# Conditioned attention and convolution layer followed by routed mixture of experts

A Trainium2 kernel in raw Bass, and a series of changes to it. Each change is traced through the code, then its result is given.

The kernel runs five engine queues in one block, and explicit semaphores order everything between them. After the attention, convolution and routing phases, 32 experts are processed as 16 pairs, expert `j` beside expert `j + HALF`, with weights in a ring of three slots that SP refills. For each pair Pool gathers token rows, TensorE transposes them into PSUM banks 0 and 1, `gate_up` writes banks 2 and 3, `turn` transposes the hidden rows into banks 4 and 5, and `down` writes banks 6 and 7. ScalarE evacuates the transposes and applies Silu, VectorE forms the hidden product and the scaled output, and Pool scatters it. Token slots come from one-hot matmuls in `slot_table`; the second table goes to bank 5, where `overflow_slots` reads it and raises `flag_ready` for the optional extra blocks.

## The inputs

The reference program's inputs, by name, type and shape:

~~~text
x: float32 [1, 512, 1024]
c: float32 [1, 1024]
w_ada: float32 [1, 1024, 6144]
b_ada: float32 [1, 6144]
w_in: float32 [1, 1024, 3072]
conv_w: float32 [1, 3, 512]
w_out: float32 [1, 1024, 1024]
ln1_g: float32 [1, 1024]
ln1_b: float32 [1, 1024]
w_router_group: float32 [1, 1024, 4]
b_router_group: float32 [1, 4]
w_router_expert: float32 [1, 1024, 32]
b_router_expert: float32 [1, 32]
w_gate: float32 [1, 32, 1024, 256]
w_up: float32 [1, 32, 1024, 256]
w_down: float32 [1, 32, 256, 1024]
ln2_g: float32 [1, 1024]
ln2_b: float32 [1, 1024]
~~~

## The kernel

This version passes the check below. Parts that the changes do not touch are left out, as marked.

~~~python
from contextlib import ExitStack
import concourse.bass as bass
from concourse import mybir
F32 = mybir.dt.float32
BF16 = mybir.dt.bfloat16
I32 = mybir.dt.int32
U32 = mybir.dt.uint32
ALU = mybir.AluOpType
ACT = mybir.ActivationFunctionType
AX = mybir.AxisListType.X
P = 128
D = 1024
T = 512
KC = D // P
TC = T // P
DA = 512
HD = 64
NH = DA // HD
NF = DA // P
CONV_W = 3
NG, EPG = 4, 8
NE = NG * EPG
FE = 256
NADA = 6
EPS = 1e-5
ALPHA = 2.0 ** 0.25
BIG = 1e30
GPAD = 8
NR = GPAD + NE
SLOTS = 64
HALF = NE // 2
NPAIR = NE // 2
NOVB = 16
NOVP = NOVB // 2
NCOL = NPAIR + NOVP
RING = 3
LAST0 = (NPAIR + RING - 1) // RING
SKIP = 4096
CW = 256
W_BUFS, ADA_BUFS = 2, 3
NADACH = NADA * D // CW
ADA1 = 2 * D // CW
COLS = [(0, 2), (2, 2), (4, 2), (6, 2)]
GRP = 6
Q, K_, V_, CB, CC, CX = (n * DA // CW for n in range(6))
W_ORDER = [K_ + 1, V_, V_ + 1, CC, CX, CB, CC + 1, CX + 1, CB + 1]
TURNS = "WW" + 9 * "A" + "W" + 3 * "A" + "W" + 3 * "A" + 2 * "W" + "A" + 3 * "W"
def stage_order():
    cols = {"W": iter([("w", w) for w in W_ORDER]), "A": iter([("ada", i) for i in range(ADA1, NADACH)])}
    return [next(cols[turn]) for turn in TURNS]
SEQ = stage_order()
assert len(SEQ) == len(W_ORDER) + NADACH - ADA1
CONV_OUT = [(kind, f) for g in range(2) for kind in ("cc", "cx", "cb") for f in (2 * g, 2 * g + 1)]
NOWHERE = 1024
OVT = 256
QROW = {3: 0, 2: 512, 0: 896, 1: 1024}
KROW = {0: 0, 1: 512, 3: 896, 2: 1024}
ZW = 1280
NPH = NH // 2
def layer_kernel(nc, x, c, w_ada, b_ada, w_in, conv_w, w_out, ln1_g, ln1_b, w_router_group,
# ... lines 61 to 63 left out
    with ctx:
        base = (nc.sbuf_base + 31) // 32 * 32
        def at(name, shape, off, dt=F32):
            return nc.alloc_sbuf_tensor_at(name, shape, dt, offset=base + off)
        def sem(name):
            return ctx.enter_context(nc.semaphore(name))
        KB = 1024
        EXP_B = 24 * KB
# ... lines 72 to 111 left out
        def sm(name, shape, dt=F32):
            n = 1
            for s in shape[1:]:
                n *= s
            o = small[0]
            small[0] += (n * (2 if dt == BF16 else 4) + 31) // 32 * 32
            return at(name, shape, o, dt)
# ... lines 119 to 148 left out
        def rtm(name, shape, dt=F32):
            n = 1
            for s in shape[1:]:
                n *= s
            o = rt[0]
            rt[0] += n * (2 if dt == BF16 else 4)
            assert rt[0] <= REST + 28 * KB
            return at(name, shape, o, dt)
# ... lines 157 to 163 left out
        rowhot = rtm("rowhot", [P, 8, P], BF16)
        oh_t = at("oh_t", [P, 2, TC, NE], rt[0] - 2 * 8 * P)
        colhot = rtm("colhot", [P, 8, 3, NPAIR], BF16)
        colhot_ov = rtm("colhot_ov", [P, 8, 3, NOVP], BF16)
        mb = rtm("mb", [P, TC, NE], BF16)
        cum = [rtm(f"cum{n}", [P, 16 + NE]) for n in range(2)]
        g4 = rtm("g4", [P, 2, TC, NG])
        sc = rtm("sc", [P, 20, 2, TC])
        ps = ctx.enter_context(nc.psum_tensor("ps", [P, 8, 512], F32))
        flat = ps.rearrange("p b n -> p (b n)")
        h2_dram = nc.dram_tensor("h2_dram", [T, D], F32, kind="Internal").ap()
        y_dram = nc.dram_tensor("y_dram", [2 * T, D], F32, kind="Internal").ap()
        ld_c, ld_b24, ld_cw, ld_br1, ld_g1, ld_b1, ld_wr, ld_br, ld_wo, ld_g2 = (
            sem(n) for n in ("ld_c", "ld_b24", "ld_cw", "ld_br1", "ld_g1", "ld_b1", "ld_wr", "ld_br", "ld_wo", "ld_g2"))
        ld_w = [sem(f"ld_w{n}") for n in range(W_BUFS)]
        ld_ada_rest = [sem(f"ld_ada_rest{n}") for n in range(ADA_BUFS)]
        ld_ada = [[sem(f"ld_ada{c}{h}") for h in range(2)] for c in range(len(COLS))]
        ld_x, ld_first = ([sem(f"{n}{c}") for c in range(len(COLS))] for n in ("ld_x", "ld_first"))
        ld_gu = [[sem(f"ld_gu{u}{e}") for e in range(2)] for u in range(RING)]
        ld_dn = [[sem(f"ld_dn{u}{e}") for e in range(2)] for u in range(RING)]
        ld_y = [[sem(f"ld_y{i}{k}") for k in range(2)] for i in range(TC)]
        st_h2 = [sem(f"st_h2{n}") for n in range(2)]
        gathered = [sem(f"gathered{u}") for u in range(RING)]
        ov_gathered, xg_clear = sem("ov_gathered"), sem("xg_clear")
        scattered = [sem(f"scattered{u}") for u in range(RING)]
        ov_ld = sem("ov_ld")
        st_out = sem("st_out")
        fills, consts = sem("fills"), sem("consts")
        exp_c, cs_ready = sem("exp_c"), sem("cs_ready")
        ada_done, cols_done = sem("ada_done"), sem("cols_done")
        cw_done, cw_ev = sem("cw_done"), sem("cw_ev")
        xt_done, xt_ev, ht_done = sem("xt_done"), sem("xt_ev"), sem("ht_done")
        proj_done, proj_ev = sem("proj_done"), sem("proj_ev")
        conv_done, conv_ev = sem("conv_done"), sem("conv_ev")
        z_done, stay_done, take_done = sem("z_done"), sem("stay_done"), sem("take_done")
        stay_masked, take_masked, scan_done = sem("stay_masked"), sem("take_masked"), sem("scan_done")
        prob_done, probt_done, probt_ev = sem("prob_done"), sem("probt_done"), sem("probt_ev")
        av_done, av_ev = sem("av_done"), sem("av_ev")
        row_done, row_ev, rows_ready, scaled = sem("row_done"), sem("row_ev"), sem("rows_ready"), sem("scaled")
        out_done, mixg_done, var_done, rstd_done = sem("out_done"), sem("mixg_done"), sem("var_done"), sem("rstd_done")
        h2_done, h2t_done, h2t_ev, logit_done = sem("h2_done"), sem("h2t_done"), sem("h2t_ev"), sem("logit_done")
        gsub_done, gexp_done, esub_done, eexp_done = sem("gsub_done"), sem("gexp_done"), sem("esub_done"), sem("eexp_done")
        mb_done, pos_done, hot_done, tab_done, slots_ready = (
            sem("mb_done"), sem("pos_done"), sem("hot_done"), sem("tab_done"), sem("slots_ready"))
        flag_ready = sem("flag_ready")
        pads = sem("pads")
        shift_done, normed = sem("shift_done"), sem("normed")
# ... lines 211 to 217 left out
        def wait(eng, s, n):
            if not isinstance(n, int) or n > 0:
                eng.wait_ge(s, n)
        def w_cols(i):
            return slice(i * CW, (i + 1) * CW)
        def acc_of(i):
            return acc_rows[:, w_cols(i - ADA1)]
        def conv_before(kind, f):
            return CONV_OUT.index((kind, f)) + 1
        ROW_BANK = (0, 1, 2, 3, 0, 1, 6, 7)
        PROJ_USED = [8, 12, 16]
        w_at = {("w", w): n for n, w in enumerate(W_ORDER)}
        def stage_of(what):
            if what[0] == "w":
                n = w_at[what]
                return w_stage[n % W_BUFS], ld_w[n % W_BUFS], n // W_BUFS
            n = what[1] - ADA1
            return ada_stage[n % ADA_BUFS], ld_ada_rest[n % ADA_BUFS], n // ADA_BUFS
        def landed(eng, what):
            buf, ld, before_it = stage_of(what)
            eng.wait_ge(ld, 16 * (before_it + 1))
            return buf
        def released(eng, what):
            if what[0] == "ada":
                eng.wait_ge(ada_done, len(COLS) + what[1] - ADA1 + 1)
            elif w_at[what] < 3:
                eng.wait_ge(proj_done, PROJ_USED[w_at[what]])
            else:
                eng.wait_ge(conv_done, 2 * (w_at[what] - 2))
        def by_channel(rows_in):
            return rows_in.rearrange("t (p k) -> t k p", k=KC)
        def zbank(h):
            return flat[:, (h % 2) * 1536:(h % 2) * 1536 + ZW]
        def expert_weights(which, ex):
            w = which[0, bass.ds(ex, 1)]
            return w
        block = ctx.enter_context(nc.Block())
        @block.sync
        def _(sp):
            def load_x(c):
                k, m = COLS[c]
                sp.dma_start(xs[:, :, k * P:(k + m) * P], x[0].rearrange("(i p) n -> p i n", p=P)[:, :, k * P:(k + m) * P]
                             ).then_inc(ld_x[c], 16)
            def load_cols(c):
                k, m = COLS[c]
                rows = w_ada[0].rearrange("(p k) n -> p k n", k=KC)
                for half in range(2):
                    ks = slice(half * KC // 2, (half + 1) * KC // 2)
                    for s in range(2):
                        sp.dma_start(ada_in[c][:, ks, s], rows[:, ks, s * D + k * P:s * D + (k + m) * P]
                                     ).then_inc(ld_ada[c][half], 16)
            def load_first(c):
                k, m = COLS[c]
                sp.dma_start(w_first[:, k:k + m], w_in[0].rearrange("(k p) n -> p k n", p=P)[:, k:k + m, 0:GRP * P]
                             ).then_inc(ld_first[c], 16)
# ... lines 273 to 284 left out
            for what in SEQ:
# ... lines 286 to 293 left out
                src = w_ada[0].rearrange("(p k) n -> p k n", k=KC) if kind == "ada" else \
                    w_in[0].rearrange("(k p) n -> p k n", p=P)
                sp.dma_start(buf[:], src[:, :, w_cols(i)]).then_inc(ld, 16)
            sp.wait_ge(ada_done, len(COLS) + NADACH - ADA1 - 1)
            sp.dma_start(w_r[:, :, 0:NG], w_router_group[0].rearrange("(p k) g -> p k g", k=KC)).then_inc(ld_wr, 16)
# ... lines 299 to 301 left out
            sp.dma_start(wo[:], w_out[0].rearrange("(k p) n -> p k n", p=P)).then_inc(ld_wo, 16)
            def load_gu(u, e, ex):
                for g, w in enumerate((w_gate, w_up)):
                    src = w[0, bass.ds(ex, 1)].rearrange("o (p k) f -> p (o k) f", k=KC)
                    sp.dma_start(w_gu[u][e][:, g], src).then_inc(ld_gu[u][e], 16)
            def load_dn(u, e, ex):
                src = w_down[0, bass.ds(ex, 1)].rearrange("o (a p) n -> p (o a) n", p=P)
                sp.dma_start(w_dn[u][e][:], src).then_inc(ld_dn[u][e], 16)
            sp.wait_ge(row_done, 6)
            sp.wait_ge(ada_done, len(COLS) + NADACH - ADA1)
            for j in range(RING):
                if j == 1:
                    sp.wait_ge(av_done, NH // 2)
                    sp.wait_ge(conv_ev, len(CONV_OUT))
                if j == 2:
                    sp.wait_ge(out_done, 2 * TC)
                for e in range(2):
                    if (j, e) == (2, 1):
                        sp.wait_ge(logit_done, TC)
                    load_gu(j, e, j + e * HALF)
                    if (j, e) == (2, 1):
                        for n in range(2):
                            sp.wait_ge(st_h2[n], 32)
                    if (j, e) != (0, 1):
                        load_dn(j, e, j + e * HALF)
            sp.wait_ge(row_done, 8)
            load_dn(0, 1, HALF)
            def refill(i, u, first=False):
                j3 = RING * i - RING + u
                sp.wait_ge(gu_done, 2 * j3 + 1)
                load_gu(u, 0, RING * i + u)
                if not first:
                    sp.wait_ge(dn_done, 2 * j3)
                    load_dn((u - 1) % RING, 1, RING * i + u - 1 + HALF)
                sp.wait_ge(gu_done, 2 * j3 + 2)
                load_gu(u, 1, RING * i + u + HALF)
                sp.wait_ge(dn_done, 2 * j3 + 1)
                load_dn(u, 0, RING * i + u)
            for u in range(RING):
                refill(1, u, first=u == 0)
            with sp.Fori(2, NPAIR // RING) as i:
                for u in range(RING):
                    refill(i, u)
            refill(NPAIR // RING, 0)
            sp.wait_ge(dn_done, NE - 2 * RING)
            load_dn(0, 1, NPAIR - 1 + HALF)
            sp.wait_ge(flag_ready, 1)
            more = sp.value_load(flag[0:1, 0:1], min_val=0, max_val=NOVB)
            with sp.If(more > 0):
                with sp.Fori(0, NOVP) as j:
                    sp.wait_ge(dn_done, NE + 2 * j)
                    for e in range(2):
                        ex = sp.value_load(blk_exp[0:1, bass.ds(j + e * NOVP, 1)], min_val=0, max_val=NE - 1)
                        for g, w in enumerate((w_gate, w_up)):
                            sp.dma_start(w_gu[0][e][:, g], w[0, bass.ds(ex, 1)].rearrange("o (p k) f -> p (o k) f", k=KC)
                                         ).then_inc(ov_ld, 16)
                        sp.dma_start(w_dn[0][e][:], w_down[0, bass.ds(ex, 1)].rearrange("o (a p) n -> p (o a) n", p=P)
                                     ).then_inc(ov_ld, 16)
                sp.wait_ge(scattered[0], 16 * (LAST0 + NOVP))
            sp.wait_ge(dn_done, NE - 3)
            sp.dma_start(g2r[:], ln2_g[0].partition_broadcast(P)).then_inc(ld_g2, 16)
# ... lines 363 to 381 left out
        def _(pool):
# ... lines 383 to 392 left out
            g.iota(highv[:], [[0, 2], [2 * P, TC]], base=0, channel_multiplier=0, allow_small_or_imprecise_dtypes=True)
            pool.wait_ge(fills, 5)
            g.affine_select(out=ident[:], in_=ident[:], compare_op=ALU.not_equal, fill=1.0, base=0,
                            pattern=[[-1, P]], channel_multiplier=1).then_inc(consts, 1)
            g.affine_select(out=before[:], in_=ones_b[:], compare_op=ALU.is_gt, fill=0.0, base=0,
                            pattern=[[1, P]], channel_multiplier=-1)
            g.memset(block_end[:], 0.0).then_inc(consts, 1)
            pool.wait_ge(consts, 2)
            for i in range(TC):
                end = QROW[i] + (i + 1) * P
                g.memset(block_end[:, end - 1:end], 1.0).then_inc(consts, 1)
            pool.wait_ge(ada_done, len(COLS))
            for n in range(2):
                g.memset(stay[n][:, ZW:ZW + 1], 1.0).then_inc(consts, 1)
            def mask(t, fill, done):
                d = t[:, P:ZW].rearrange("p (j t) -> p j t", t=3 * P)[:, :, 2 * P:]
                g.affine_select(out=d, in_=d, compare_op=ALU.is_gt, fill=fill, base=0,
                                pattern=[[0, 3], [-1, P]], channel_multiplier=1).then_inc(done, 1)
                d = t[:, QROW[0]:QROW[0] + P]
                g.affine_select(out=d, in_=d, compare_op=ALU.is_gt, fill=fill, base=0,
                                pattern=[[-1, P]], channel_multiplier=1).then_inc(done, 1)
            for h in range(NH):
                pool.wait_ge(stay_done, h + 1)
                mask(stay[h % 2], 1.0, stay_masked)
                pool.wait_ge(take_done, h + 1)
                mask(prob[h % 2], 0.0, take_masked)
            pool.wait_ge(rows_ready, 1)
            g.tensor_scalar(g1r[:], g1r[:], ALPHA, None, ALU.mult).then_inc(scaled, 1)
            g.tensor_scalar(b1r[:], b1r[:], ALPHA, None, ALU.mult).then_inc(scaled, 1)
            def inv_std(n):
                pool.wait_ge(var_done, n + 1)
                g.tensor_tensor(rstd[:, n:n + 1], var_e[:, n:n + 1], mh[:], ALU.pow).then_inc(rstd_done, 1)
            def x1_rows(i):
                pool.wait_ge(scaled, 2)
                pool.wait_ge(normed, i + 1)
                g.tensor_tensor(xs[:, i], xs[:, i], g1r[:], ALU.mult).then_inc(pool_did, 1)
                pool.wait_ge(pool_did, i + 1)
                g.tensor_tensor(xs[:, i], xs[:, i], b1r[:], ALU.add).then_inc(x1_done, 1)
            def gather(j, buf, sem_done):
                g.indirect_dma_start(out=buf[:], out_offset=None, in_=h2_dram,
                                     in_offset=bass.IndirectOffsetOnAxis(ap=slot_tok[:, j:j + 1], axis=0),
                                     bounds_check=T - 1, oob_is_err=False).then_inc(sem_done, 16)
            def scatter(j, buf, sem_done):
                g.indirect_dma_start(out=y_dram, out_offset=bass.IndirectOffsetOnAxis(ap=slot_row[:, j:j + 1], axis=0),
                                     in_=buf[:], in_offset=None,
                                     bounds_check=2 * T - 1, oob_is_err=False).then_inc(sem_done, 16)
            def inv_std_shift(n):
                inv_std(n)
                pool.wait_ge(rstd_done, n + 1)
                g.tensor_tensor(shift_n[:, n:n + 1], neg_mean[:, n:n + 1], rstd[:, n:n + 1], ALU.mult).then_inc(shift_done, 1)
            for i in range(TC):
                inv_std_shift(i)
                if i < TC - 1:
                    x1_rows(i)
            pool.wait_ge(out_done, 2 * TC)
            g.memset(xg[0][:], 0.0).then_inc(xg_clear, 1)
            pool.wait_ge(mixg_done, 2 * TC)
            g.memset(xg[1][:], 0.0).then_inc(xg_clear, 1)
            pool.wait_ge(slots_ready, 1)
            for n in range(2):
                pool.wait_ge(st_h2[n], 32)
            for j in range(RING):
                if j == 2:
                    x1_rows(TC - 1)
                    pool.wait_ge(x1_done, TC)
                    g.memset(xg[2][:], 0.0).then_inc(xg_clear, 1)
                pool.wait_ge(xg_clear, j + 1)
                gather(j, xg[j], gathered[j])
            for j in range(NPAIR):
                u = j % RING
                if j + RING < NPAIR:
                    pool.wait_ge(xe_done, j + 1)
                    gather(j + RING, xg[u], gathered[u])
                pool.wait_ge(y_ev, 2 * j + 2)
                scatter(j, ysb[u], scattered[u])
            pool.wait_ge(flag_ready, 1)
            more = pool.value_load(flag[0:1, 0:1], min_val=0, max_val=NOVB)
            with pool.If(more > 0):
                pool.wait_ge(xe_done, NPAIR)
                for j in range(NOVP):
                    pool.wait_ge(xe_done, NPAIR + j)
                    gather(NPAIR + j, xg[0], ov_gathered)
                    pool.wait_ge(y_ev, NE + 2 * j + 2)
                    scatter(NPAIR + j, ysb[0], scattered[0])
            inv_std(TC)
            inv_std_shift(TC + 1)
            pool.wait_ge(divided, 1)
            g.tensor_tensor(xs[:, 1], xs[:, 1], g2r[:], ALU.mult).then_inc(pool_did, 1)
            inv_std(TC + 2)
            inv_std(TC + 3)
            pool.wait_ge(pool_did, TC + 1)
            g.tensor_tensor(xs[:, 1], xs[:, 1], bb2r[:], ALU.add).then_inc(fin_done[1], 1)
        @block.scalar
        def _(act):
# ... lines 487 to 498 left out
            for n in range(16):
                act.wait_ge(proj_done, n + 1)
                src = ps[:, n % 8]
                if n < 4:
                    s.mul(qT[:, n], src, HD ** -0.5).then_inc(proj_ev, 1)
                elif n < 8:
                    s.copy(kT[:, n - 4], src).then_inc(proj_ev, 1)
                else:
                    half, i = divmod(n - 8, TC)
                    s.copy(v[:, i, w_cols(half)], src[:, 0:CW]).then_inc(proj_ev, 1)
            def sigmoids(h):
                act.wait_ge(z_done, h // 2 + 1)
                if h >= 2:
                    act.wait_ge(prob_done, h - 1)
                s.activation(stay[h % 2][:, 0:ZW], zbank(h), ACT.Sigmoid, scale=-1.0).then_inc(stay_done, 1)
                if h >= 2:
                    act.wait_ge(probt_done, h - 1)
                s.activation(prob[h % 2][:], zbank(h), ACT.Sigmoid).then_inc(take_done, 1)
# ... lines 517 to 524 left out
            def probs_out(h):
                act.wait_ge(probt_done, h + 1)
                if h >= 2:
                    act.wait_ge(av_done, h // 2)
                s.copy(probT[h % 2][:], zbank(h)).then_inc(probt_ev, 1)
            def av_out(p):
                act.wait_ge(av_done, p + 1)
                s.copy(mixT[:, p], ps[:, 7]).then_inc(av_ev, 1)
# ... lines 533 to 545 left out
            def row_out(r):
                act.wait_ge(row_done, r + 1)
                dst = (gate1r, b2r, a2r, gate2r)[r // 2]
                s.copy(dst[:, (r % 2) * 512:(r % 2 + 1) * 512], ps[:, ROW_BANK[r]]).then_inc(row_ev, 1)
            act.wait_ge(conv_done, len(CONV_OUT))
            for r in range(6):
                row_out(r)
            def store_h2(i):
                act.dma_start(h2_dram.rearrange("(i p) n -> i p n", p=P)[i], h2p[i % 2][:]).then_inc(st_h2[i % 2], 16)
            def normal(i):
                act.wait_ge(shift_done, i + 1)
                s.activation(xs[:, i], xs[:, i], ACT.Identity, scale=rstd[:, i:i + 1], bias=shift_n[:, i:i + 1]
                             ).then_inc(normed, 1)
# ... lines 559 to 568 left out
            for half in range(2):
                ks = slice(half * KC // 2, (half + 1) * KC // 2)
                act.wait_ge(h2t_done, TC + half)
                act.wait_ge(logit_done, TC - 1)
                s.copy(h2T[:, ks].rearrange("p k t -> p (k t)"), flat[:, half * 512:(half + 1) * 512]).then_inc(h2t_ev, 1)
            normal(TC - 1)
            act.wait_ge(gsub_done, 1)
# ... lines 576 to 580 left out
            def xe_copy(j, u):
                act.wait_ge(xe_done, j + 1)
                if not isinstance(j, int) or j >= RING:
                    act.wait_ge(gu_done, 2 * j - 2 * RING + 2)
                s.copy(xT[u].rearrange("p k t -> p (k t)"), flat[:, 0:D]).then_inc(xe_ev, 1)
            def hid_t(y, e):
                act.wait_ge(tr_done, y + 1)
                if not isinstance(y, int) or y >= 2:
                    act.wait_ge(dn_done, y - 1)
                s.copy(hidT[e][:], ps[:, 4 + e, 0:P]).then_inc(tr_ev, 1)
            def silu(y, e):
                act.wait_ge(gu_done, y + 1)
                if not isinstance(y, int) or y >= 2:
                    act.wait_ge(hid_done, y - 1)
                s.activation(silu_sb[e][:], ps[:, 2 + e, 0:P], ACT.Silu).then_inc(silu_done, 1)
            def pair(i, u, first=False, last=False):
                j = RING * i + u
                if not first:
                    hid_t(2 * j - 1, 1)
                silu(2 * j, 0)
                hid_t(2 * j, 0)
                silu(2 * j + 1, 1)
                if not last:
                    xe_copy(j + 1, (u + 1) % RING)
            act.wait_ge(xe_half, 1)
            s.copy(xT[0][:, 0:KC // 2].rearrange("p k t -> p (k t)"), flat[:, 0:512]).then_inc(xe_half_ev, 1)
            act.wait_ge(xe_done, 1)
            s.copy(xT[0][:, KC // 2:].rearrange("p k t -> p (k t)"), flat[:, 512:D]).then_inc(xe_ev, 1)
            for u in range(RING):
                pair(0, u, first=u == 0)
# ... lines 611 to 614 left out
            hid_t(NE - 1, 1)
            act.wait_ge(flag_ready, 1)
            more = act.value_load(flag[0:1, 0:1], min_val=0, max_val=NOVB)
            with act.If(more > 0):
                with act.Fori(0, NOVP) as j:
                    act.wait_ge(xe_done, NPAIR + j + 1)
                    s.copy(xT[0].rearrange("p k t -> p (k t)"), flat[:, 0:D]).then_inc(xe_ev, 1)
                    for e in range(2):
                        act.wait_ge(gu_done, NE + 2 * j + e + 1)
                        s.activation(silu_sb[e][:], ps[:, 2 + e, 0:P], ACT.Silu).then_inc(silu_done, 1)
                        act.wait_ge(tr_done, NE + 2 * j + e + 1)
# ... lines 626 to 632 left out
        def _(dve):
            w = nc.vector
            count = [0]
            def did(ins):
                count[0] += 1
                ins.then_inc(dve_did, 1)
            def settle():
                dve.wait_ge(dve_did, count[0])
            def link(ins):
                did(ins)
                settle()
# ... lines 644 to 680 left out
            w.tensor_copy(b_cols[:, 0], shift_b).then_inc(cw_ev, 1)
            w.tensor_scalar(b_cols[:, 1], scale_b, 1.0, None, ALU.add).then_inc(cw_ev, 1)
            dve.wait_ge(cw_ev, 3)
            for c in range(len(COLS)):
# ... lines 685 to 718 left out
            for p in range(NPH):
# ... lines 720 to 724 left out
                for i in ada_in_pair[p]:
                    ada(i)
            dve.wait_ge(row_ev, 6)
            dve.wait_ge(ld_g1, 16)
            dve.wait_ge(ld_b1, 16)
# ... lines 730 to 735 left out
            def moments(n):
                settle()
                link(w.bn_aggr(mv[:, n], bn[:]))
                if n < TC + 2:
                    did(w.tensor_scalar(neg_mean[:, n:n + 1], mv[:, n, 0:1], -1.0, None, ALU.mult))
                w.tensor_scalar(var_e[:, n:n + 1], mv[:, n, 1:2], EPS, None, ALU.add).then_inc(var_done, 1)
            for i in range(TC):
                wait(dve, h2_done, i)
# ... lines 744 to 804 left out
            MO = T // SLOTS - 1
            def pick(dst, per_expert):
                link(w.tensor_tensor(oh_t[:], oh[:], per_expert, ALU.mult))
                link(w.tensor_reduce(dst, oh_t[:], AX, ALU.add))
            def column_hot(hot, col, n):
                colb = kc8(col).unsqueeze(2).to_broadcast([P, 8, n])
                link(w.tensor_tensor(hot[:, :, 2], colb, iota[:, 0:n].unsqueeze(1).to_broadcast([P, 8, n]), ALU.is_equal))
                for part, vals in enumerate((lowv, highv)):
                    did(w.tensor_tensor(hot[:, :, part], hot[:, :, 2], kc8(vals[:]).unsqueeze(2).to_broadcast([P, 8, n]),
                                        ALU.mult))
            def row_hot(row):
                return w.tensor_tensor(rowhot[:], kc8(row).unsqueeze(2).to_broadcast([P, 8, P]),
                                       iota[:].unsqueeze(1).to_broadcast([P, 8, P]), ALU.is_equal)
            def slots_of(tab, first, n):
                ta, tb = lem.rearrange("p c e -> p (c e)")[:, 0:n], lem.rearrange("p c e -> p (c e)")[:, n:2 * n]
                link(w.tensor_scalar(ta, tab[:, 2], -1.0, -float(SKIP), ALU.add, ALU.mult))
                link(w.tensor_tensor(tb, tab[:, 0], ta, ALU.add))
                link(w.tensor_tensor(slot_row[:, first:first + n], tab[:, 1], tb, ALU.add))
                return w.tensor_scalar(slot_tok[:, first:first + n], slot_row[:, first:first + n], 1, None,
                                       ALU.logical_shift_right)
# ... lines 825 to 833 left out
            link(w.scalar_tensor_tensor(out=rowv, in0=beyond, scalar=float(NOWHERE), in1=rowv, op0=ALU.mult, op1=ALU.add))
            row_hot(rowv).then_inc(hot_done, 1)
            w.tensor_tensor(g4[:, 0], lg[:, :, 0:NG], g_top[:, :, 0:1].to_broadcast([P, TC, NG]), ALU.subtract
                            ).then_inc(gsub_done, 1)
# ... lines 838 to 846 left out
            def blocks_beyond(dst, count, n, least):
                over_m = ot[:, 0:n * MO].rearrange("p (e m) -> p e m", m=MO)
                link(w.tensor_tensor(over_m, count.unsqueeze(2).to_broadcast([P, n, MO]),
                                     iota[:, 1:MO + 1].unsqueeze(1).to_broadcast([P, n, MO]), least))
                link(w.tensor_reduce(dst, over_m, AX, ALU.add))
# ... lines 852 to 875 left out
            for half in range(2):
                b3 = oh_t[:].rearrange("p k c e -> p (k c) e")
                link(w.tensor_tensor(b3, incl.unsqueeze(1).to_broadcast([P, 8, NE]),
                                     iota[:, 8 * half:8 * half + 8].unsqueeze(2).to_broadcast([P, 8, NE]), ALU.is_le))
                link(w.tensor_reduce(sc[:, 15 + half].rearrange("p k c -> p (k c)"), b3, AX, ALU.add))
            link(w.tensor_scalar(blk_exp[:], sc[:, 15:17].rearrange("p n k c -> p (n k c)"), float(NE - 1), None, ALU.min))
            column_hot(colhot_ov, colo, NOVP)
            settle()
            row_hot(rowv).then_inc(hot_done, 1)
            def overflow_slots():
                dve.wait_ge(tab_done, 2)
                link(slots_of(ps[:, 5, OVT:OVT + 3 * NOVP].rearrange("p (s n) -> p s n", s=3), NPAIR, NOVP))
                w.tensor_copy(flag[:], incl[:, NE - 1:NE]).then_inc(flag_ready, 1)
                dve.wait_ge(flag_ready, 1)
            def hidden(y, e):
                dve.wait_ge(silu_done, y + 1)
                if not isinstance(y, int) or y >= 2:
                    dve.wait_ge(tr_done, y - 1)
                w.tensor_tensor(hid[e][:], ps[:, 2 + e, P:2 * P], silu_sb[e][:], ALU.mult).then_inc(hid_done, 1)
            def y_out(y, e, u, i=0):
                dve.wait_ge(dn_done, y + 1)
                if e == 0 and (not isinstance(i, int) or i > 0):
                    dve.wait_ge(scattered[u], 16 * i)
                for b in range(2):
                    ins = w.tensor_tensor(ysb[u][e * HD:(e + 1) * HD, b * 512:(b + 1) * 512],
                                          ps[b * HD:(b + 1) * HD, 6 + e, :],
                                          gate2r[b * HD:(b + 1) * HD, b * 512:(b + 1) * 512], ALU.mult)
                ins.then_inc(y_ev, 1)
            def pair(i, u, first=False):
                j = RING * i + u
                hidden(2 * j, 0)
                if first:
                    overflow_slots()
                else:
                    y_out(2 * j - 1, 1, (u - 1) % RING)
                hidden(2 * j + 1, 1)
                y_out(2 * j, 0, u, i)
            dve.wait_ge(row_ev, 8)
            for u in range(RING):
                pair(0, u, first=u == 0)
            with dve.Fori(1, NPAIR // RING) as i:
                for u in range(RING):
                    pair(i, u)
            dve.wait_ge(xe_done, NPAIR - 2)
            for i in range(1, TC):
                for k in range(2):
                    w.tensor_scalar(diag[:, i - 1, k], ident[:], wk[:, k, i:i + 1], None, ALU.mult).then_inc(diag_done, 1)
            pair(NPAIR // RING, 0)
            y_out(NE - 1, 1, 0)
            more = dve.value_load(flag[0:1, 0:1], min_val=0, max_val=NOVB)
            with dve.If(more > 0):
                with dve.Fori(0, NOVP) as j:
                    dve.wait_ge(scattered[0], 16 * LAST0 + 16 * j)
                    for e in range(2):
# ... lines 930 to 936 left out
                        ins.then_inc(y_ev, 1)
            def statistics(i, src):
                for n in range(2):
                    did(w.bn_stats(bn[:, n], src[:, n * 512:(n + 1) * 512]))
                moments(TC + i)
            def centre(i, src):
                settle()
                w.scalar_tensor_tensor(out=xs[:, i], in0=src, scalar=mv[:, TC + i, 0:1], in1=g2r[:],
                                       op0=ALU.subtract, op1=ALU.mult).then_inc(centred, 1)
            def finish(i, cols):
                dve.wait_ge(rstd_done, TC + i + 1)
                w.scalar_tensor_tensor(out=xs[:, i, cols], in0=xs[:, i, cols], scalar=rstd[:, TC + i:TC + i + 1],
                                       in1=bb2r[:, cols], op0=ALU.mult, op1=ALU.add).then_inc(fin_done[i], 1)
            def tile_sum(i):
                dve.wait_ge(summed, 2 * i)
                return flat[:, (i - 1) * D:i * D]
# ... lines 953 to 973 left out
        def _(pe):
# ... lines 975 to 990 left out
            def turn_x(k):
                if k > 0:
                    pe.wait_ge(xt_ev, k)
                for i in range(TC):
                    ins = t.transpose(ps[:, GRP, i * P:(i + 1) * P], xs[:, i, k * P:(k + 1) * P], ident[:])
                ins.then_inc(xt_done, 1)
            def project_first(k, tiles):
                pe.wait_ge(ht_done, k + 1)
                for n in tiles:
                    ins = t.matmul(ps[:, n], w_first[:, k, n * P:(n + 1) * P], hT[:, k], start=k == 0, stop=k == KC - 1)
                    if k == KC - 1:
                        ins.then_inc(proj_done, 1)
# ... lines 1003 to 1024 left out
            def proj_bank():
                n = out_n[0]
                if n >= 8:
                    pe.wait_ge(proj_ev, n - 7)
                out_n[0] += 1
                return ps[:, n % 8]
# ... lines 1031 to 1094 left out
            def spread_row(r):
                t.matmul(ps[:, ROW_BANK[r]], ones[:], acc_rows[:, r * 512:(r + 1) * 512], start=True, stop=True
                         ).then_inc(row_done, 1)
# ... lines 1098 to 1110 left out
            def transpose_h2(i, halves=1):
                pe.wait_ge(row_ev, 6)
                if i > 0:
                    pe.wait_ge(h2t_ev, i)
                for half in range(halves):
                    pe.wait_ge(h2_done, i + 1 + half)
                    for k in range(half * KC // halves, (half + 1) * KC // halves):
                        ins = t.transpose(flat[:, k * P:(k + 1) * P], by_channel(h2p[i % 2])[:, k], ident[:])
                    ins.then_inc(h2t_done, 1)
            def route(i, halves=1):
                for half in range(halves):
                    pe.wait_ge(h2t_ev, i + 1 + half)
                    for k in range(half * KC // halves, (half + 1) * KC // halves):
                        ins = t.matmul(ps[:, 2 + i // 3, i % 3 * NR:(i % 3 + 1) * NR], h2T[:, k], w_r[:, k],
                                       start=k == 0, stop=k == KC - 1)
                ins.then_inc(logit_done, 1)
# ... lines 1127 to 1132 left out
            for r in (4, 5):
                pe.wait_ge(row_ev, r - 3)
                spread_row(r)
            project_out(1)
# ... lines 1137 to 1152 left out
            for c in range(TC):
                ins = t.matmul(ps[:, 5, P:P + NE], ones_b[:], mb[:, c], start=False, stop=c == TC - 1, skip_group_check=True)
            ins.then_inc(pos_done, 1)
            def slot_table(n, to, cols):
                pe.wait_ge(hot_done, n)
                for c in range(8):
                    ins = t.matmul(to, rowhot[:, c], cols[:, c].rearrange("p s n -> p (s n)"), start=c == 0, stop=c == 7)
                ins.then_inc(tab_done, 1)
            slot_table(1, ps[:, 4, 0:3 * NPAIR], colhot)
            pe.wait_ge(ada_done, len(COLS) + NADACH - ADA1)
            for r in (6, 7):
                spread_row(r)
            def expert_rows(u, sem_done, sem_half=None):
                for k in range(KC):
                    if sem_half is not None and k == KC // 2:
                        ins.then_inc(sem_half, 1)
                    ins = t.transpose(flat[:, k * P:(k + 1) * P], by_channel(xg[u])[:, k], ident[:])
                ins.then_inc(sem_done, 1)
            def gate_up(e, u, slot, sem_done, second_half=None):
                for k in range(KC):
                    if second_half is not None and k == KC // 2:
                        pe.wait_ge(second_half, 1)
                    for a in range(2):
                        ins = t.matmul(ps[a * SLOTS:(a + 1) * SLOTS, 2 + e, 0:2 * P],
                                       xT[u][:, k, e * SLOTS:(e + 1) * SLOTS],
                                       w_gu[slot][e][:, :, k, a * P:(a + 1) * P], start=k == 0, stop=k == KC - 1)
                ins.then_inc(sem_done, 1)
            def down(e, slot, sem_done):
                for a in range(2):
                    for b in range(2):
                        ins = t.matmul(ps[b * SLOTS:(b + 1) * SLOTS, 6 + e, :], hidT[e][:, a * SLOTS:(a + 1) * SLOTS],
                                       w_dn[slot][e][:, a, b * 512:(b + 1) * 512], start=a == 0, stop=a == 1)
                ins.then_inc(sem_done, 1)
            def turn(y, e):
                pe.wait_ge(hid_done, y + 1)
                if not isinstance(y, int) or y >= 2:
                    pe.wait_ge(tr_ev, y - 1)
                t.transpose(ps[:, 4 + e, 0:P], hid[e][:], ident[:]).then_inc(tr_done, 1)
            def finish(y, e, u, i):
                pe.wait_ge(tr_ev, y + 1)
                pe.wait_ge(ld_dn[u][e], 16 * (i + 1))
                if not isinstance(y, int) or y >= 2:
                    pe.wait_ge(y_ev, y - 1)
                down(e, u, dn_done)
            def pair(i, u, first=False, last=False):
                j = RING * i + u
                pu, pi = ((u - 1) % RING, i - 1 if u == 0 else i)
                if not first:
                    turn(2 * j - 1, 1)
                if first:
                    pe.wait_ge(xe_half_ev, 1)
                else:
                    pe.wait_ge(xe_ev, j + 1)
                pe.wait_ge(ld_gu[u][0], 32 * (i + 1))
                if not first:
                    pe.wait_ge(hid_done, 2 * j - 1)
                gate_up(0, u, u, gu_done, xe_ev if first else None)
                if first:
                    slot_table(2, ps[:, 5, OVT:OVT + 3 * NOVP], colhot_ov)
                    pe.wait_ge(row_ev, 8)
                else:
                    finish(2 * j - 1, 1, pu, pi)
                turn(2 * j, 0)
                pe.wait_ge(ld_gu[u][1], 32 * (i + 1))
                if not first:
                    pe.wait_ge(hid_done, 2 * j)
                gate_up(1, u, u, gu_done)
                if not last:
                    nu = (u + 1) % RING
                    pe.wait_ge(gathered[nu], 16 * ((i + 1 if nu == 0 else i) + 1))
                    pe.wait_ge(xe_ev, j + 1)
                    expert_rows(nu, xe_done)
                finish(2 * j, 0, u, i)
            pe.wait_ge(gathered[0], 16)
            expert_rows(0, xe_done, xe_half)
            for u in range(RING):
                pair(0, u, first=u == 0)
            with pe.Fori(1, NPAIR // RING) as i:
                for u in range(RING):
                    pair(i, u)
            pair(NPAIR // RING, 0, last=True)
            turn(NE - 1, 1)
            finish(NE - 1, 1, 0, NPAIR // RING)
            pe.wait_ge(flag_ready, 1)
            more = pe.value_load(flag[0:1, 0:1], min_val=0, max_val=NOVB)
            with pe.If(more > 0):
                with pe.Fori(0, NOVP) as j:
                    pe.wait_ge(ov_gathered, 16 * (j + 1))
                    pe.wait_ge(y_ev, NE + 2 * j)
                    expert_rows(0, xe_done)
                    pe.wait_ge(xe_ev, NPAIR + j + 1)
                    pe.wait_ge(ov_ld, 96 * (j + 1))
                    for e in range(2):
                        gate_up(e, 0, 0, gu_done)
                        pe.wait_ge(hid_done, NE + 2 * j + e + 1)
                        t.transpose(ps[:, 4 + e, 0:P], hid[e][:], ident[:]).then_inc(tr_done, 1)
# ... lines 1249 to 1263 left out
_INS = ["x", "c", "w_ada", "b_ada", "w_in", "conv_w", "w_out", "ln1_g", "ln1_b", "w_router_group",
        "b_router_group", "w_router_expert", "b_router_expert", "w_gate", "w_up", "w_down", "ln2_g", "ln2_b"]
_OUTS = [((1, T, D), "float32")]
def kernel(**inputs):
# ... lines 1268 to 1273 left out
    for name in _INS:
        a = _np.ascontiguousarray(inputs[name])
        arrays[f"in_{name}_dram"] = a
        args.append(nc.dram_tensor(f"in_{name}_dram", a.shape, _mybir.dt.from_np(a.dtype), kind="ExternalInput").ap())
    for i, (shape, dtype) in enumerate(_OUTS):
        dt = _mybir.dt.from_np(_np.dtype(dtype))
        args.append(nc.dram_tensor(f"out_{i}_dram", shape, dt, kind="ExternalOutput").ap())
# ... lines 1281 to 1284 left out
~~~

## The check

Each version is built for the chip and then run in the instruction-level simulator with its race detector on. The run must end, and the outputs must be finite and agree with the reference within bounds. A version can fail by a data race (a PSUM bank conflict among them), a semaphore race, a deadlock, NaN or inf, wrong values, a read of memory that it has not written, or a refusal by the build. The simulator fills memory that was never written with NaN and refuses most reads of bytes that still belong to an earlier tile.

## Change 1, to the kernel above

~~~diff
--- before.py
+++ after.py
@@ -179,6 +179,7 @@
         ld_ada_rest = [sem(f"ld_ada_rest{n}") for n in range(ADA_BUFS)]
         ld_ada = [[sem(f"ld_ada{c}{h}") for h in range(2)] for c in range(len(COLS))]
         ld_x, ld_first = ([sem(f"{n}{c}") for c in range(len(COLS))] for n in ("ld_x", "ld_first"))
+        half_done, ld_half = sem("half_done"), sem("ld_half")
         ld_gu = [[sem(f"ld_gu{u}{e}") for e in range(2)] for u in range(RING)]
         ld_dn = [[sem(f"ld_dn{u}{e}") for e in range(2)] for u in range(RING)]
         ld_y = [[sem(f"ld_y{i}{k}") for k in range(2)] for i in range(TC)]
@@ -325,11 +326,20 @@
                     if (j, e) != (0, 1):
                         load_dn(j, e, j + e * HALF)
             sp.wait_ge(row_done, 8)
+            sp.wait_ge(gathered[0], 16)
             load_dn(0, 1, HALF)
             def refill(i, u, first=False):
                 j3 = RING * i - RING + u
-                sp.wait_ge(gu_done, 2 * j3 + 1)
-                load_gu(u, 0, RING * i + u)
+                if first:
+                    for half, (used, landed_sem) in enumerate(((half_done, ld_half), (gu_done, ld_gu[u][0]))):
+                        ks = slice(half * KC // 2, (half + 1) * KC // 2)
+                        sp.wait_ge(used, 1)
+                        for g, w in enumerate((w_gate, w_up)):
+                            src = w[0, RING].rearrange("(p k) f -> p k f", k=KC)
+                            sp.dma_start(w_gu[u][0][:, g, ks], src[:, ks]).then_inc(landed_sem, 16)
+                else:
+                    sp.wait_ge(gu_done, 2 * j3 + 1)
+                    load_gu(u, 0, RING * i + u)
                 if not first:
                     sp.wait_ge(dn_done, 2 * j3)
                     load_dn((u - 1) % RING, 1, RING * i + u - 1 + HALF)
@@ -453,6 +463,7 @@
                 pool.wait_ge(st_h2[n], 32)
             for j in range(RING):
                 if j == 2:
+                    pool.wait_ge(hot_done, 2)
                     x1_rows(TC - 1)
                     pool.wait_ge(x1_done, TC)
                     g.memset(xg[2][:], 0.0).then_inc(xg_clear, 1)
@@ -904,11 +915,11 @@
             def pair(i, u, first=False):
                 j = RING * i + u
                 hidden(2 * j, 0)
+                if not first:
+                    y_out(2 * j - 1, 1, (u - 1) % RING)
+                hidden(2 * j + 1, 1)
                 if first:
                     overflow_slots()
-                else:
-                    y_out(2 * j - 1, 1, (u - 1) % RING)
-                hidden(2 * j + 1, 1)
                 y_out(2 * j, 0, u, i)
             dve.wait_ge(row_ev, 8)
             for u in range(RING):
@@ -1168,9 +1179,10 @@
                         ins.then_inc(sem_half, 1)
                     ins = t.transpose(flat[:, k * P:(k + 1) * P], by_channel(xg[u])[:, k], ident[:])
                 ins.then_inc(sem_done, 1)
-            def gate_up(e, u, slot, sem_done, second_half=None):
+            def gate_up(e, u, slot, sem_done, second_half=None, sem_half=None):
                 for k in range(KC):
                     if second_half is not None and k == KC // 2:
+                        ins.then_inc(sem_half, 1)
                         pe.wait_ge(second_half, 1)
                     for a in range(2):
                         ins = t.matmul(ps[a * SLOTS:(a + 1) * SLOTS, 2 + e, 0:2 * P],
@@ -1206,11 +1218,8 @@
                 pe.wait_ge(ld_gu[u][0], 32 * (i + 1))
                 if not first:
                     pe.wait_ge(hid_done, 2 * j - 1)
-                gate_up(0, u, u, gu_done, xe_ev if first else None)
-                if first:
-                    slot_table(2, ps[:, 5, OVT:OVT + 3 * NOVP], colhot_ov)
-                    pe.wait_ge(row_ev, 8)
-                else:
+                gate_up(0, u, u, gu_done, *((xe_ev, half_done) if first else ()))
+                if not first:
                     finish(2 * j - 1, 1, pu, pi)
                 turn(2 * j, 0)
                 pe.wait_ge(ld_gu[u][1], 32 * (i + 1))
@@ -1222,7 +1231,12 @@
                     pe.wait_ge(gathered[nu], 16 * ((i + 1 if nu == 0 else i) + 1))
                     pe.wait_ge(xe_ev, j + 1)
                     expert_rows(nu, xe_done)
+                if first:
+                    slot_table(2, ps[:, 5, OVT:OVT + 3 * NOVP], colhot_ov)
+                    pe.wait_ge(row_ev, 8)
                 finish(2 * j, 0, u, i)
+                if first:
+                    pe.wait_ge(flag_ready, 1)
             pe.wait_ge(gathered[0], 16)
             expert_rows(0, xe_done, xe_half)
             for u in range(RING):
~~~

The change splits the first refill of `w_gu[0][0]` into halves under `half_done` and `ld_half`, moves `overflow_slots` and the second `slot_table` later, and adds waits on `gathered[0]`, `hot_done` and `flag_ready`. Two things are to be checked: whether both refilled halves have landed before `gate_up` reads them in `pair(1, 0)`, and whether `overflow_slots` reads PSUM bank 5 apart from every TensorE write there.

`ins.then_inc(sem_half, 1)` sits on the last matmul of `k` = 3, and matmuls complete in order, so `half_done` frees slices 0 to 3 and `gu_done` 1 frees the rest. SP issues two first-half DMAs, then two second-half DMAs, each with 128 partitions outermost and so on all 16 DMA engines. `ld_gu[0][0]` gets 32 from the first load and 32 from the second half; `pair(1, 0)` waits for 64, and no later load adds to it before `gu_done` 7. The Trainium skill, "DMA: Bandwidth & Descriptors", states that an engine's increment lands only after all its earlier writes. At 64 every engine has therefore landed its first-half bytes too.

TensorE writes to bank 5 up to `slot_table(2, ...)` are complete at `tab_done` 2, which `overflow_slots` awaits. The next write there, `turn(1, 1)`, stands behind `pe.wait_ge(flag_ready, 1)`, and `flag_ready` rises after `link(slots_of(...))` has settled. That wait closes no circle: `hidden(1, 1)`, ahead of `overflow_slots`, needs `gate_up(1, ...)` and, through `hid_t(0, 0)` ahead of `silu(1, 1)` on ScalarE, `turn(0, 0)`, both already issued. The waits on `gathered[0]` and `hot_done` close none either: `gather(0)` stands ahead of Pool's new wait and needs none of the expert weights that SP holds back, and `hot_done` 2 is raised ahead of `pair(0, 0)`.

Verdict: it passes the check.

Result: the version passed the check.

## Change 2, to the kernel above

~~~diff
--- before.py
+++ after.py
@@ -453,6 +453,7 @@
                 pool.wait_ge(st_h2[n], 32)
             for j in range(RING):
                 if j == 2:
+                    pool.wait_ge(hot_done, 2)
                     x1_rows(TC - 1)
                     pool.wait_ge(x1_done, TC)
                     g.memset(xg[2][:], 0.0).then_inc(xg_clear, 1)
@@ -904,11 +905,11 @@
             def pair(i, u, first=False):
                 j = RING * i + u
                 hidden(2 * j, 0)
+                if not first:
+                    y_out(2 * j - 1, 1, (u - 1) % RING)
+                hidden(2 * j + 1, 1)
                 if first:
                     overflow_slots()
-                else:
-                    y_out(2 * j - 1, 1, (u - 1) % RING)
-                hidden(2 * j + 1, 1)
                 y_out(2 * j, 0, u, i)
             dve.wait_ge(row_ev, 8)
             for u in range(RING):
~~~

The change makes the Pool queue wait for `hot_done` to reach 2 before `x1_rows(TC - 1)`, and in the first pair moves `overflow_slots` after `hidden(2 * j + 1, 1)`. Two things are to be checked: whether VectorE reaches the second `hot_done` increment without Pool work queued behind that wait, and whether `overflow_slots` finishes reading PSUM bank 5 before `turn(1, 1)` writes that bank.

The second `hot_done` increment is on the `row_hot(rowv)` that VectorE issues before `pair(0, 0)`. The printed lines leading to it, from the `blk_exp` computation through `column_hot(colhot_ov, colo, NOVP)` and `settle()`, wait only on VectorE's own `dve_did`. `gather(0)` and `gather(1)` are queued ahead of Pool's new wait, so the first place closes no circle.

In the first pair VectorE now runs `hidden(0, 0)`, `hidden(1, 1)`, then `overflow_slots()`. `hidden(1, 1)` raises `hid_done` to 2 before `slots_of` starts reading columns 256 to 279 of bank 5. On TensorE, `pair(0, 1)` opens with `turn(1, 1)`. Its only wait is `pe.wait_ge(hid_done, y + 1)`, that is 2, because `y` = 1 skips the `tr_ev` wait; it then writes columns 0 to 127 of bank 5. Nothing between them makes TensorE await the reads in `slots_of`.

Both accesses cover all 128 partitions. The Trainium skill, "PSUM — Partial Sum Buffer", states that two engines in one bank and quadrant collide even at disjoint columns, so the transpose races the table read.

Verdict: it fails with a data race.

Result: the version failed with a data race.

~~~text
PsumBankConflict: PSUM bank conflict (core 0): PE WRITE(ps) and the earlier DVE READ(ps) both use PSUM bank 5, partitions 0-31, and nothing orders them: the earlier instruction is DVE instruction #364 and engine PE is only synchronized with DVE instructions through #363. Two engines may not access one 2048-byte PSUM bank within the same 32-partition quadrant at the same time, reads included and whether or not their bytes overlap (here partitions 0-127 on DVE and 0-127 on PE): the bank is one single-ported RAM per partition and the hardware does not arbitrate. On trn2 the NEFF runs to completion and NRT reports TRAINIUM_NC_ERROR_TYPE_PSUM_COLLISION (NRT_EXEC_COMPLETED_WITH_ERR, code 1004), a colliding read can return corrupted data and a colliding Activation or DVE write is mostly dropped; measured for every pairing of a PE write, an Activation read or write and a DVE read or write in one block, clean across quadrants and across banks. Order the two with a semaphore wait, or put them on different banks. (neuron-cc's scheduler fences such pairs, in a pass concourse does not run; Tile serializes the accesses to each PSUM bank.)
[cut]
~~~

## Change 3, on top of change 1

~~~diff
--- before.py
+++ after.py
@@ -1235,12 +1235,11 @@
                     slot_table(2, ps[:, 5, OVT:OVT + 3 * NOVP], colhot_ov)
                     pe.wait_ge(row_ev, 8)
                 finish(2 * j, 0, u, i)
-                if first:
-                    pe.wait_ge(flag_ready, 1)
             pe.wait_ge(gathered[0], 16)
             expert_rows(0, xe_done, xe_half)
             for u in range(RING):
                 pair(0, u, first=u == 0)
+            pe.wait_ge(ld_half, 32)
             with pe.Fori(1, NPAIR // RING) as i:
                 for u in range(RING):
                     pair(i, u)
~~~

The change removes the TensorE wait on `flag_ready` at the end of the first pair and adds a wait for `ld_half` to reach 32 ahead of the `Fori` loop. Two things are to be checked: whether `overflow_slots` finishes reading PSUM bank 5 before `turn(1, 1)` writes that bank, and whether both refilled halves of `w_gu[0][0]` have landed before `pair(1, 0)` reads them.

In the version it starts from, VectorE's first pair runs `hidden(0, 0)`, `hidden(1, 1)`, then `overflow_slots()`, so `hid_done` is 2 before the table read begins. That read is released by `tab_done` 2, raised by the last matmul of `slot_table(2, ...)`. TensorE then waits for `row_ev` 8 and runs `finish(0, 0)`, which needs `tr_ev` and `ld_dn[0][0]` and issues four matmuls into bank 6. With the `flag_ready` wait gone, `turn(1, 1)` follows, asking only for `hid_done` 2.

It writes columns 0 to 127 of bank 5 while `slots_of` may be reading columns 256 to 279, both on 128 partitions. `tab_done` 2 orders VectorE behind the table matmuls, not behind this transpose. The Trainium skill, "PSUM — Partial Sum Buffer", states that such a pair collides in hardware whatever the columns.

The weight refill is sound: two first-half DMAs add 32 to `ld_half`, which TensorE awaits before the `Fori`, and `ld_gu[0][0]` 64 covers the second half. The race in bank 5 remains.

Verdict: it fails with a data race.

Result: the version failed with a data race.

~~~text
PsumBankConflict: PSUM bank conflict (core 0): DVE READ(ps) and the earlier PE WRITE(ps) both use PSUM bank 5, partitions 0-31, and nothing orders them: the earlier instruction is PE instruction #632 and engine DVE is only synchronized with PE instructions through #627. Two engines may not access one 2048-byte PSUM bank within the same 32-partition quadrant at the same time, reads included and whether or not their bytes overlap (here partitions 0-127 on PE and 0-127 on DVE): the bank is one single-ported RAM per partition and the hardware does not arbitrate. On trn2 the NEFF runs to completion and NRT reports TRAINIUM_NC_ERROR_TYPE_PSUM_COLLISION (NRT_EXEC_COMPLETED_WITH_ERR, code 1004), a colliding read can return corrupted data and a colliding Activation or DVE write is mostly dropped; measured for every pairing of a PE write, an Activation read or write and a DVE read or write in one block, clean across quadrants and across banks. Order the two with a semaphore wait, or put them on different banks. (neuron-cc's scheduler fences such pairs, in a pass concourse does not run; Tile serializes the accesses to each PSUM bank.)
[cut]
~~~
